# Source and queue of the activation block loads: finer first-block pieces issued from GpSimd, and the second block's token-major rows rebuilt on chip by TensorE transposes

A Trainium2 kernel in raw Bass, reviewed for correctness before it was run.

## The reference

~~~python
import math
import jax
import jax.numpy as jnp
from jax import lax
import numpy as np
D_MODEL = 2048
BATCH = 1
SEQ = 256
DEPTH = 1
ALPHA = (2.0 * DEPTH) ** 0.25
BETA = (8.0 * DEPTH) ** -0.25
LN_EPS = 1e-5
RMS_EPS = 1e-6
HG_DK = 128
HG_DV = 128
HG_HEADS = D_MODEL // 128
HG_WIDTH = HG_HEADS * HG_DK
HG_CHUNK = 64
AT_DH = 128
AT_HEADS = D_MODEL // 128
AT_WIDTH = AT_HEADS * AT_DH
KV_RANK = D_MODEL // 8
IDX_HEADS = 16
IDX_DIM = 128
TOPK_MAX = 256
Q_BLOCK = 128
REL_BUCKETS = 32
REL_MAX_DIST = 128
MEM_LEN = 256
MEM_HEADS = 4
MEM_DH = D_MODEL // MEM_HEADS
PEER_HEADS = 8
PEER_NKEYS = 128
PEER_N = PEER_NKEYS * PEER_NKEYS
PEER_DKEY = 256
PEER_TOPK = 16
PEER_BLOCK = 128
IN_SIZES = (HG_WIDTH, HG_WIDTH, HG_WIDTH, HG_WIDTH, AT_WIDTH, KV_RANK, IDX_HEADS * IDX_DIM, IDX_DIM, IDX_HEADS, D_MODEL, D_MODEL)
IN_COLS = sum(IN_SIZES)
kernel_name = 'hgrn2_dsa_peer_gated_hybrid'
def layer_norm(x, g, b):
    xf = x.astype(jnp.float32)
    mu = jnp.mean(xf, axis=-1, keepdims=True)
    var = jnp.mean(jnp.square(xf - mu), axis=-1, keepdims=True)
    return ((xf - mu) * lax.rsqrt(var + LN_EPS) * g + b).astype(x.dtype)
def rms_norm(x, g):
    xf = x.astype(jnp.float32)
    return (xf * lax.rsqrt(jnp.mean(xf * xf, axis=-1, keepdims=True) + RMS_EPS) * g).astype(x.dtype)
def split_columns(t, sizes):
    idx, acc = [], 0
    for s in sizes[:-1]:
        acc += s
        idx.append(acc)
    return jnp.split(t, idx, axis=-1)
def t5_bucket(dist):
    max_exact = REL_BUCKETS // 2
    d = jnp.maximum(dist, 0)
    large = max_exact + (jnp.log(jnp.maximum(d, 1).astype(jnp.float32) / max_exact)
                         / math.log(REL_MAX_DIST / max_exact) * (REL_BUCKETS - max_exact)).astype(jnp.int32)
    large = jnp.minimum(large, REL_BUCKETS - 1)
    return jnp.where(d < max_exact, d, large)
def hgrn2_branch(q, f_raw, i, g_out, lb, norm_g):
    B, S, _ = q.shape
    C = HG_CHUNK
    N = S // C
    f = lb + (1.0 - lb) * jax.nn.sigmoid(f_raw.astype(jnp.float32))
    log_f = jnp.log(f)
    k = 1.0 - f
    def heads(t, d):
        return t.astype(jnp.float32).reshape(B, N, C, HG_HEADS, d).transpose(0, 3, 1, 2, 4)
    qh, kh, vh, gl = heads(q, HG_DK), heads(k, HG_DK), heads(i, HG_DV), heads(log_f, HG_DK)
    G = jnp.cumsum(gl, axis=3)
    G_last = G[:, :, :, -1:, :]
    G_ref = G[:, :, :, C // 2 - 1:C // 2, :]
    a = jnp.einsum('bhnik,bhnjk->bhnij', qh * jnp.exp(G - G_ref), kh * jnp.exp(G_ref - G))
    a = jnp.where(jnp.tril(jnp.ones((C, C), dtype=bool)), a, 0.0)
    o_intra = jnp.einsum('bhnij,bhnjv->bhniv', a, vh)
    q_dec = qh * jnp.exp(G)
    k_dec = kh * jnp.exp(G_last - G)
    chunk_decay = jnp.exp(G_last[:, :, :, 0, :])
    def step(state, xs):
        qd, kd, vc, dec = xs
        o = jnp.einsum('bhik,bhkv->bhiv', qd, state)
        state = dec[..., None] * state + jnp.einsum('bhjk,bhjv->bhkv', kd, vc)
        return state, o
    s0 = jnp.zeros((B, HG_HEADS, HG_DK, HG_DV), jnp.float32)
    mv = lambda t: jnp.moveaxis(t, 2, 0)
    _, o_inter = lax.scan(step, s0, (mv(q_dec), mv(k_dec), mv(vh), mv(chunk_decay)))
    o = o_intra + jnp.moveaxis(o_inter, 0, 2)
    o = o.transpose(0, 2, 3, 1, 4).reshape(B, S, HG_HEADS, HG_DV)
    o = rms_norm(o, norm_g.reshape(HG_HEADS, HG_DV).astype(jnp.float32))
    o = o.reshape(B, S, HG_WIDTH) * jax.nn.silu(g_out.astype(jnp.float32))
    return o.astype(q.dtype)
def dsa_branch(q, ckv, iq, ik, iw, kv_norm_g, ik_norm_g, ik_norm_b, w_uk, w_uv, rel_bias):
    B, S, _ = q.shape
    K = min(TOPK_MAX, S // 4)
    nb = S // Q_BLOCK
    ckv = rms_norm(ckv, kv_norm_g)
    ik = layer_norm(ik, ik_norm_g, ik_norm_b)
    q = q.reshape(B, S, AT_HEADS, AT_DH)
    q_lat = jnp.einsum('bshd,hrd->bshr', q, w_uk) * AT_DH ** -0.5
    iq = iq.reshape(B, S, IDX_HEADS, IDX_DIM)
    iw = iw * IDX_HEADS ** -0.5
    key_pos = jnp.arange(S, dtype=jnp.int32)
    def blocks(t):
        return jnp.moveaxis(t.reshape(B, nb, Q_BLOCK, *t.shape[2:]), 1, 0)
    def one_block(args):
        q_lat_b, iq_b, iw_b, start = args
        t_pos = start + jnp.arange(Q_BLOCK, dtype=jnp.int32)
        s_idx = jnp.einsum('bqhd,bsd->bqhs', iq_b, ik) * IDX_DIM ** -0.5
        score = jnp.einsum('bqhs,bqh->bqs', jax.nn.relu(s_idx), iw_b).astype(jnp.float32)
        score = jnp.where(key_pos[None, :] <= t_pos[:, None], score, -jnp.inf)
        _, sel = lax.top_k(score, K)
        valid = sel <= t_pos[None, :, None]
        c_sel = jax.vmap(lambda c, idx: c[idx])(ckv, sel)
        logits = jnp.einsum('bqhr,bqkr->bqhk', q_lat_b, c_sel).astype(jnp.float32)
        bias = rel_bias[t5_bucket(t_pos[None, :, None] - sel)]
        logits = logits + jnp.moveaxis(bias, -1, 2).astype(jnp.float32)
        logits = jnp.where(valid[:, :, None, :], logits, -jnp.inf)
        p = jax.nn.softmax(logits, axis=-1).astype(c_sel.dtype)
        o_lat = jnp.einsum('bqhk,bqkr->bqhr', p, c_sel)
        return jnp.einsum('bqhr,hrd->bqhd', o_lat, w_uv)
    starts = jnp.arange(nb, dtype=jnp.int32) * Q_BLOCK
    o = lax.map(one_block, (blocks(q_lat), blocks(iq), blocks(iw), starts))
    return jnp.moveaxis(o, 0, 1).reshape(B, S, AT_WIDTH)
def memory_cross_attention(x, mem, w_q, w_k, w_v, w_o):
    B, S, D = x.shape
    M = mem.shape[1]
    q = (x @ w_q).reshape(B, S, MEM_HEADS, MEM_DH)
    k = (mem @ w_k).reshape(B, M, MEM_HEADS, MEM_DH)
    v = (mem @ w_v).reshape(B, M, MEM_HEADS, MEM_DH)
    logits = jnp.einsum('bshd,bmhd->bhsm', q, k).astype(jnp.float32) * MEM_DH ** -0.5
    p = jax.nn.softmax(logits, axis=-1).astype(v.dtype)
    o = jnp.einsum('bhsm,bmhd->bshd', p, v).reshape(B, S, D)
    return o @ w_o
def peer_ffn(x, w_query, sub_keys, expert_u, expert_v):
    B, S, D = x.shape
    T = B * S
    xt = x.reshape(T, D)
    q = (xt @ w_query).reshape(T, PEER_HEADS, 2, PEER_DKEY // 2)
    s = jnp.einsum('thpd,hpnd->thpn', q, sub_keys).astype(jnp.float32)
    v_half, i_half = lax.top_k(s, PEER_TOPK)
    cand = v_half[:, :, 0, :, None] + v_half[:, :, 1, None, :]
    cand_idx = i_half[:, :, 0, :, None] * PEER_NKEYS + i_half[:, :, 1, None, :]
    top_s, top_pos = lax.top_k(cand.reshape(T, PEER_HEADS, -1), PEER_TOPK)
    experts = jnp.take_along_axis(cand_idx.reshape(T, PEER_HEADS, -1), top_pos, axis=-1)
    gate = jax.nn.softmax(top_s, axis=-1).astype(x.dtype)
    E = PEER_HEADS * PEER_TOPK
    nb = T // PEER_BLOCK
    def one_block(args):
        xb, eb, gb = args
        h = jax.nn.gelu(jnp.einsum('td,ted->te', xb, expert_u[eb]), approximate=False)
        return jnp.einsum('te,ted->td', gb * h, expert_v[eb])
    y = lax.map(one_block, (xt.reshape(nb, PEER_BLOCK, D), experts.reshape(nb, PEER_BLOCK, E),
                            gate.reshape(nb, PEER_BLOCK, E)))
    return y.reshape(B, S, D)
def setup_inputs(seed: int = 0) -> dict:
    key = jax.random.key(seed)
    ks = jax.random.split(key, 32)
    L, D = DEPTH, D_MODEL
    nrm = lambda k, shape, s: jax.random.normal(k, shape, jnp.float32) * s
    return {
        'x': nrm(ks[0], (BATCH, SEQ, D), 1.0),
        'mem': nrm(ks[1], (BATCH, MEM_LEN, D), 1.0),
        'w_in': nrm(ks[2], (L, D, IN_COLS), D ** -0.5),
        'lb_logits': nrm(ks[3], (L + 1, HG_WIDTH), 0.1),
        'hg_norm_g': 1.0 + nrm(ks[4], (L, HG_WIDTH), 0.02),
        'kv_norm_g': 1.0 + nrm(ks[5], (L, KV_RANK), 0.02),
        'ik_norm_g': 1.0 + nrm(ks[6], (L, IDX_DIM), 0.02),
        'ik_norm_b': nrm(ks[7], (L, IDX_DIM), 0.02),
        'w_uk': nrm(ks[8], (L, AT_HEADS, KV_RANK, AT_DH), KV_RANK ** -0.5),
        'w_uv': nrm(ks[9], (L, AT_HEADS, KV_RANK, AT_DH), KV_RANK ** -0.5 * BETA),
        'rel_bias': nrm(ks[10], (REL_BUCKETS, AT_HEADS), 0.5),
        'w_branch_a': nrm(ks[11], (L, HG_WIDTH, D), HG_WIDTH ** -0.5 * BETA),
        'w_branch_b': nrm(ks[12], (L, AT_WIDTH, D), AT_WIDTH ** -0.5 * BETA),
        'w_mix_out': nrm(ks[13], (L, D, D), D ** -0.5 * BETA),
        'ln1_g': 1.0 + nrm(ks[14], (L, D), 0.02),
        'ln1_b': nrm(ks[15], (L, D), 0.02),
        'w_cq': nrm(ks[16], (L, D, D), D ** -0.5),
        'w_ck': nrm(ks[17], (L, D, D), D ** -0.5),
        'w_cv': nrm(ks[18], (L, D, D), D ** -0.5 * BETA),
        'w_co': nrm(ks[19], (L, D, D), D ** -0.5 * BETA),
        'ln2_g': 1.0 + nrm(ks[20], (L, D), 0.02),
        'ln2_b': nrm(ks[21], (L, D), 0.02),
        'w_pq': nrm(ks[22], (L, D, PEER_HEADS * PEER_DKEY), D ** -0.5),
        'peer_keys': nrm(ks[23], (L, PEER_HEADS, 2, PEER_NKEYS, PEER_DKEY // 2), (PEER_DKEY // 2) ** -0.5),
        'peer_u': nrm(ks[24], (L, PEER_N, D), D ** -0.5),
        'peer_v': nrm(ks[25], (L, PEER_N, D), BETA),
        'ln3_g': 1.0 + nrm(ks[26], (L, D), 0.02),
        'ln3_b': nrm(ks[27], (L, D), 0.02),
    }
def reference(x, mem, w_in, lb_logits, hg_norm_g, kv_norm_g, ik_norm_g, ik_norm_b, w_uk, w_uv,
              rel_bias, w_branch_a, w_branch_b, w_mix_out, ln1_g, ln1_b, w_cq, w_ck, w_cv, w_co,
              ln2_g, ln2_b, w_pq, peer_keys, peer_u, peer_v, ln3_g, ln3_b):
    lower_bounds = jnp.cumsum(jax.nn.softmax(lb_logits.astype(jnp.float32), axis=0), axis=0)
    h = x
    for l in range(DEPTH):
        proj = h @ w_in[l]
        hq, hf, hi, hg, aq, ackv, aiq, aik, aiw, gate_a, gate_b = split_columns(proj, IN_SIZES)
        ya = hgrn2_branch(hq, hf, hi, hg, lower_bounds[l], hg_norm_g[l]) @ w_branch_a[l]
        yb = dsa_branch(aq, ackv, aiq, aik, aiw, kv_norm_g[l], ik_norm_g[l], ik_norm_b[l],
                        w_uk[l], w_uv[l], rel_bias) @ w_branch_b[l]
        mix = (jax.nn.sigmoid(gate_a) * ya + jax.nn.sigmoid(gate_b) * yb) @ w_mix_out[l]
        h = layer_norm(ALPHA * h + mix, ln1_g[l], ln1_b[l])
        ca = memory_cross_attention(h, mem, w_cq[l], w_ck[l], w_cv[l], w_co[l])
        h = layer_norm(ALPHA * h + ca, ln2_g[l], ln2_b[l])
        ff = peer_ffn(h, w_pq[l], peer_keys[l], peer_u[l], peer_v[l])
        h = layer_norm(ALPHA * h + ff, ln3_g[l], ln3_b[l])
    return h
_drawn_inputs = setup_inputs
def setup_inputs(seed=0):
    import zlib
    import numpy as np
    out = dict(_drawn_inputs(seed))
    spreads = {}
    factors = {'hg_norm_g': 5.447,
     'kv_norm_g': 8.0,
     'ik_norm_g': 5.139,
     'ik_norm_b': 6.561,
     'ln3_g': 2.897,
     'ln3_b': 2.826}
    for name, (base, spread) in spreads.items():
        noise = np.random.default_rng([zlib.crc32(name.encode()), seed]).standard_normal(out[name].shape)
        drawn = base * np.exp(spread * noise) if base else spread * noise
        out[name] = jnp.asarray(drawn.astype(out[name].dtype))
    for name, factor in factors.items():
        out[name] = (out[name] * factor).astype(out[name].dtype)
    return out
~~~

## The kernel before

This version passed the check below.

Parts that the change does not touch are left out, as marked.

~~~python
import math
from contextlib import ExitStack
import numpy as np
import concourse.bass as bass
from concourse import mybir
F32 = mybir.dt.float32
U32 = mybir.dt.uint32
ALU = mybir.AluOpType
ACT = mybir.ActivationFunctionType
AX = mybir.AxisListType
P = 128
D = 2048
SEQ = 256
TB = SEQ // P
KT = D // P
UN = 256
UPM = D // UN
DEPTH = 1
ALPHA = (2.0 * DEPTH) ** 0.25
LN_EPS = 1e-5
RMS_EPS = 1e-6
HEADS = 16
PAIRS = HEADS // 2
CHUNK = 64
NCH = SEQ // CHUNK
AT_DH = 128
IDX_DIM = 128
TOPK = min(256, SEQ // 4)
REL_BUCKETS = 32
REL_MAX_DIST = 128
MEM_HEADS = 4
MEM_DH = D // MEM_HEADS
PEER_HEADS = 8
NKEYS = 128
PK = 16
NE = PEER_HEADS * PK
BATCH = 4
BATCHES = NE // BATCH
PIECES = 4
QUADS = HEADS // 4
RING = 3
SLOTS = 6
HALF = 56
FIRST = 72
SOON = 78
GATED = 118
BEGUN = 12
VECTOR_AT = ((0, 64), (32, 96))
SCORES = SLOTS + 2 * RING
OPEN, SHUT = 46, 18
MASKED = -1e30
TAKEN = -3e38
C_HQ, C_HF, C_HI, C_HG, C_AQ = 0, D, 2 * D, 3 * D, 4 * D
C_CKV = 5 * D
C_IQ = C_CKV + 256
C_IK = C_IQ + D
IK_COLS = IDX_DIM + HEADS
C_GA = C_IK + IK_COLS
C_GB = C_GA + D
U_CKV, U_IK = 0, 1
U_HG = 2
U_CK = U_HG + 4 * PAIRS
U_IQ = U_CK + UPM
U_GA = U_IQ + UPM
U_AQ = U_GA + 2 * UPM
U_WB = U_AQ + 2 * UPM
U_MIX = U_WB + UPM
U_CV = U_MIX + UPM
U_CQ = U_CV + UPM
U_CO = U_CQ + UPM
U_PQ = U_CO + UPM
UNITS = U_PQ + UPM
SPARSE = (("AQ", 0), ("AQ", 1), ("GB", 0), ("AQ", 2), ("GB", 1), ("AQ", 3), ("GB", 2), ("GB", 3))
# ... lines 74 to 85 left out
PLACE = {key: n for n, key in enumerate(load_order())}
LOADS = len(PLACE)
# ... lines 88 to 93 left out
def steps_in_order():
    order = []
    for tb in range(TB):
        if tb == 0:
            order.append((0, "S0", 0))
# ... lines 99 to 116 left out
KV_AT = [[sparse_unit("AQ", 2), sparse_unit("AQ", 3), sparse_unit("GB", 2) + 1],
         [sparse_unit(name, j) + 1 for name, j in SPARSE[2:]]]
STEP = {s: n for n, s in enumerate(steps_in_order())}
# ... lines 120 to 127 left out
def arrivals():
# ... lines 129 to 137 left out
    for e in range(NE):
        order.append(("U", NE + e))
        upto = min(SOON + 4 + 4 * (e + 1) // 3, TB * NE)
        order += [("V", s) for s in range(done, upto)]
        done = upto
    order += [("V", s) for s in range(done, TB * NE)]
    return order, late
ARRIVALS, LATE = arrivals()
RING_FREE = (LATE - 2, LATE, LATE + 4)
# ... lines 147 to 160 left out
ROWS = row_buffers()
LAST_SCORES = [row for row in ARRIVALS if ROWS[row][0] == SCORES][-1]
def group(tb):
    return 4 // (tb + 1)
K_ID, K_MEAN, K_AMASK, K_RESET, K_CAUS, K_IOTA = 0, 128, 256, 384, 896, 1280
K_ALPHA = 1296
K_END = 1424
# ... lines 168 to 192 left out
def trunk_layer(nc, x_tok, x_cols, mem_cols, units, const, hits, rel_bias, lb_logits, hg_norm, ln2_cols, kv_g, ik_g, ik_b,
                w_ukv, keys_cols, ln_rows, peer_u, peer_v, rb_scratch, out):
    kc_scratch = nc.dram_tensor("kc_scratch", (P, 4096), F32, kind="Internal").ap()
    vc_scratch = nc.dram_tensor("vc_scratch", (P, 4096), F32, kind="Internal").ap()
    with ExitStack() as ctx:
        def sem(name):
            return ctx.enter_context(nc.semaphore(name))
        SIZE = 53200
        arena = ctx.enter_context(nc.sbuf_tensor("arena", [P, SIZE], F32))
# ... lines 202 to 209 left out
        W = [inside(w_ring, 4096 * s, 4096) for s in range(RING)]
        rows_area = take(SLOTS * D)
        C = take(K_END)
        R_X, R_O, R_M, R_B, H0, H1, acc = (take(D) for _ in range(7))
        S = take(8192)
        scores = take(D)
# ... lines 216 to 220 left out
        stats = take(96)
        gates = [take(NE) for _ in range(TB)]
        experts = [take(NE).bitcast(U32) for _ in range(TB)]
        v16 = take(32)
        i16 = take(32).bitcast(U32)
# ... lines 226 to 230 left out
        idxh = take(2 * PK)
        dots = [take(NE) for _ in range(TB)]
        h_tok = [H0, H1]
        xt = R_X
        oh = gate_b = h_t = R_O
        mix = oc_t = keys_t = R_M
        mix_t = R_O
        ob_t = R_B
        states = H1
        mem_t = inside(rows_area, 0, 4096)
        kc_t = inside(rows_area, 4096, 4096)
# ... lines 242 to 286 left out
        cmax, cneg, csum, crec = (inside(small, 132 + n, 1) for n in range(4))
        ln2_g, ln2_b = inside(small, 136, KT), inside(small, 152, KT)
        warm = inside(small, 168, 1)
        g8 = inside(small, 176, 8)
        PS = ctx.enter_context(nc.psum_tensor("PS", [P, 8, 512], F32))
        PJ = [PS[:, b, :] for b in range(4)]
        B = [PS[:, 4 + b, :] for b in range(4)]
# ... lines 294 to 306 left out
        def halves(region, i, n):
            return region.rearrange("p (k c) -> p k c", k=KT)[:, i * KT // 2:(i + 1) * KT // 2, n * P:(n + 1) * P]
        def packed(region):
            return region.rearrange("p (k c) -> p k c", k=KT // 2)
        def kv_place(name, j, f, t):
            if name == "CK":
# ... lines 313 to 323 left out
        proj_done = sem("proj_done")
        evac_done = sem("evac_done")
        act_chain, dve_chain = sem("act_chain"), sem("dve_chain")
        const_in, mem_in, row_in, rb_in, rb_out = (
            sem(n) for n in ("const_in", "mem_in", "row_in", "rb_in", "rb_out"))
        norm_rows_in = [sem(f"norm_rows_in{n}") for n in range(TB)]
        ln_in = [sem(f"ln_in{n}") for n in range(TB)]
        x_in = [sem(f"x_in{n}") for n in range(PIECES)]
        w0_in = [sem(f"w0_in{n}") for n in range(PIECES - 1)]
        x1_in = sem("x1_in")
        th_in = [sem(f"th_in{n}") for n in range(2)]
        ukv_in = [sem(f"ukv_in{n}") for n in range(2)]
        xtok_in = [sem(f"xtok_in{n}") for n in range(TB)]
        keys_in, fin_in, out_done, ln2c_in = (sem(n) for n in ("keys_in", "fin_in", "out_done", "ln2c_in"))
        kept_out = sem("kept_out")
        kv_head_in = [sem(f"kv_head_in{n}") for n in range(2)]
        f_ready, lf_ready, g_ready, ex_ready, qk_ready = (sem(n) for n in ("f_ready", "lf_ready", "g_ready", "ex_ready", "qk_ready"))
        kd_ps, kd_sb, at_ps, at_sb, u_ps, st_sb, ot_ps, sq_sb, ms_ps, rs_sb, t2_done, gate_rd, oh_done = (
            sem(n) for n in ("kd_ps", "kd_sb", "at_ps", "at_sb", "u_ps", "st_sb", "ot_ps", "sq_sb", "ms_ps", "rs_sb",
                             "t2_done", "gate_rd", "oh_done"))
        ss_done, mv_done, rn_done, cn_done, cn_ps, cn_sb, eps_set, rb_ps, rb_sb = (
            sem(n) for n in ("ss_done", "mv_done", "rn_done", "cn_done", "cn_ps", "cn_sb", "eps_set", "rb_ps", "rb_sb"))
        lbe_done, lbd_done = sem("lbe_done"), sem("lbd_done")
        sidx_ps, relu_sb, acc_done, sel_done = (sem(n) for n in ("sidx_ps", "relu_sb", "acc_done", "sel_done"))
        mixa_done, mixb_done = sem("mixa_done"), sem("mixb_done")
# ... lines 349 to 368 left out
        def _(sp):
# ... lines 370 to 391 left out
                        sp.dma_start(row_vectors[norm][c % 2][place:place + 1, :],
                                     ln_rows[2 * norm + n:2 * norm + n + 1, c * 512:(c + 1) * 512]).then_inc(vec_in, 16)
            def load_kept(m):
                if m < 2:
                    sp.wait_ge(mixb_done, 8)
                else:
                    sp.wait_ge(co_ps, MEM_HEADS + m - 1)
                there = kv_head[m % 2]
                sp.dma_start(there[:, 0:1024], kc_scratch[:, m * 1024:(m + 1) * 1024]).then_inc(kv_head_in[m % 2], 16)
                sp.dma_start(there[:, 1024:2048], vc_scratch[:, m * 1024:(m + 1) * 1024]).then_inc(kv_head_in[m % 2], 16)
            x_block = x_cols.rearrange("p (k t) -> p k t", k=KT)
            for n in range(PIECES):
                ks = slice(n * KT // PIECES, (n + 1) * KT // PIECES)
                cols = slice(n * 4096 // PIECES, (n + 1) * 4096 // PIECES)
                sp.dma_start(xt.rearrange("p (k t) -> p k t", k=KT)[:, ks, :], x_block[:, ks, 0:P]).then_inc(x_in[n], 16)
                sp.dma_start(W[0][:, cols], units[U_CKV][:, cols]).then_inc(w_landed[0] if n == PIECES - 1 else w0_in[n], 16)
            for tb, u in load_order():
                if (tb, u) != (0, U_CKV):
                    load_unit(tb, u)
                if tb == 0 and u == U_HG + 1:
                    sp.dma_start(C, const).then_inc(const_in, 16)
                if u == U_GA + 6:
                    sp.wait_ge(ot_ps, QUADS * (tb + 1))
                    for pair in range(2):
                        load_low_rank(tb, pair)
                    if tb == 1:
                        sp.dma_start(H1, x_tok[:, D:2 * D]).then_inc(xtok_in[1], 16)
                if u == (sparse_unit("AQ", 1) if tb else sparse_unit("AQ", 0)) + 1:
                    for g in range(2):
                        load_bias(tb, g)
                if tb == 0 and u in KV_AT[0]:
                    j = KV_AT[0].index(u)
                    sp.wait_ge(kv_ps, j + 1)
                    for pair in range(2 * j + 2, 2 * j + 4):
                        load_low_rank(tb, pair)
                    if j < 2:
                        load_bias(tb, j + 2)
                if tb == 1 and u in KV_AT[1]:
                    pair = 2 + KV_AT[1].index(u)
# ... lines 431 to 433 left out
                if tb == 0 and u == U_WB + 2:
                    sp.dma_start(xt.rearrange("p (k t) -> p k t", k=KT), x_block[:, :, P:2 * P]).then_inc(x1_in, 16)
                if tb == 0 and u == U_CQ + 2:
                    sp.dma_start(row_kv, kv_g.partition_broadcast(P)).then_inc(norm_rows_in[1], 16)
# ... lines 438 to 451 left out
                    sp.wait_ge(proj_done, computed(tb, U_CO + UPM - 1))
                    sp.dma_start(keys_t, keys_cols).then_inc(keys_in, 16)
            sp.wait_ge(h_final, 2)
            load_vectors(2)
            for tb in range(TB):
                done = acc if tb == 0 else fin_x
                for c in range(4):
                    sp.wait_ge(fin_done, 4 * tb + c + 1)
                    sp.dma_start(out[tb][:, c * 512:(c + 1) * 512], done[:, c * 512:(c + 1) * 512]).then_inc(out_done, 16)
            sp.wait_ge(out_done, 16 * 4 * TB)
        @block.gpsimd
        def _(pool):
            nc.gpsimd.memset(eps_ln, LN_EPS).then_inc(eps_set, 1)
            nc.gpsimd.memset(eps_rms, RMS_EPS).then_inc(eps_set, 1)
            pool.wait_ge(x_in[PIECES - 1], 16)
            pool.dma_start(lbr, lb_logits).then_inc(row_in, 16)
            pool.dma_start(hgn, hg_norm).then_inc(row_in, 16)
            pool.dma_start(inside(small, 136, 2 * KT), ln2_cols).then_inc(ln2c_in, 16)
            pool.dma_start(row_kv, kv_g.partition_broadcast(P)).then_inc(norm_rows_in[0], 16)
            pool.dma_start(row_ikg, ik_g.partition_broadcast(P)).then_inc(norm_rows_in[0], 16)
            pool.dma_start(row_ikb, ik_b.partition_broadcast(P)).then_inc(norm_rows_in[0], 16)
            pool.dma_start(table[0:32, 0:384], hits).then_inc(rb_in, 16)
            pool.dma_start(table[0:32, 384:400], rel_bias).then_inc(rb_in, 16)
            pool.wait_ge(evac_done, evacuated(0, "F", 2))
            pool.dma_start(mem_t, mem_cols).then_inc(mem_in, 16)
            pool.wait_ge(rb_sb, 1)
            for n in range(UPM):
                pool.wait_ge(evac_done, evacuated(0, "CK", n))
                pool.dma_start(rb_scratch[:, n * 16:(n + 1) * 16, :],
                               table[0:16, 512:896].unsqueeze(1).to_broadcast([16, 16, 384])).then_inc(rb_out, 16)
            pool.dma_start(H0, x_tok[:, 0:D]).then_inc(xtok_in[0], 16)
            pool.dma_start(kc_scratch, kc_t).then_inc(kept_out, 16)
            for n in range(2):
                if n:
                    pool.wait_ge(h_done, 1)
                else:
                    pool.wait_ge(mixb_done, 4)
                pool.dma_start(ln_g[0], ln_rows[2 * n].partition_broadcast(P)).then_inc(ln_in[0], 16)
                pool.dma_start(ln_b[0], ln_rows[2 * n + 1].partition_broadcast(P)).then_inc(ln_in[0], 16)
                if n == 0:
                    pool.wait_ge(evac_done, evacuated(0, "CV", UPM - 1))
                    for b in range(2):
                        pool.dma_start(vc_scratch.rearrange("p (m b x) -> p b m x", m=MEM_HEADS, b=2)[:, b],
# ... lines 495 to 497 left out
            def gather(kind, s):
# ... lines 499 to 502 left out
                if before is None:
                    if b == SCORES:
                        pool.wait_ge(chosen, PEER_HEADS)
                    elif b >= SLOTS:
                        pool.wait_ge(proj_done, max(p for p in range(LOADS) if p % RING == (b - SLOTS) // 2) + 1)
                elif before[0] == "U":
                    pool.wait_ge(dot_done, before[1] + 1)
                elif on_vector(before[1]):
                    pool.wait_ge(v_summed, summed_to(before[1]))
                else:
# ... lines 513 to 520 left out
        def _(pe):
            mm = nc.tensor.matmul
            def unit(tb, u, step, at, rows, act_t, width=P, halves=(0, 1), ks=range(KT), inputs=None, cols=UN):
                p, s = PLACE[tb, u], STEP[step]
                w, bank = W[p % RING], PJ[s % 4]
                parts = 2 if not rows or width > P else 1
                for n in [n for n in halves if n < parts]:
                    if n == 0 and ks[0] == 0:
                        if p:
                            pe.wait_ge(w_landed[p % RING], 16 * (p // RING + 1))
                        if at == 0 and s >= 4:
                            pe.wait_ge(evac_done, bank_free(s))
                    for k in ks if n == halves[0] else range(KT):
                        if inputs and n == 0:
                            inputs(k)
# ... lines 536 to 539 left out
                        else:
                            lhs = w[:, k * UN + n * P:k * UN + (n + 1) * P]
                            rhs = act_t[:, k * width:(k + 1) * width]
                            first = at + n * width
                        ins = mm(bank[:, first:first + rhs.shape[1]], lhs, rhs, start=k == 0, stop=k == KT - 1)
                    if n == parts - 1 and k == KT - 1:
                        ins.then_inc(proj_done, 1)
            def unit_begun(tb, u, step, at, ks, act_t, inputs=None):
                p, s = PLACE[tb, u], STEP[step]
                w = W[p % RING]
                if ks[0] == 0:
                    pe.wait_ge(w_landed[p % RING], 16 * (p // RING + 1))
                    if at == 0:
                        pe.wait_ge(evac_done, s - 3)
                for k in ks:
                    if inputs:
                        inputs(k)
                    mm(PJ[s % 4][:, at:at + UN], act_t[:, k * P:(k + 1) * P], w[:, k * UN:(k + 1) * UN],
                       start=(at, k) == (0, 0), stop=k == BEGUN - 1, skip_group_check=True)
            def unit_ended(tb, u, step, at, act_t):
                p, s = PLACE[tb, u], STEP[step]
                w = W[p % RING]
                for k in range(BEGUN, KT):
                    ins = mm(PJ[s % 4][:, at:at + UN], act_t[:, k * P:(k + 1) * P], w[:, k * UN:(k + 1) * UN],
                             start=False, stop=k == KT - 1, skip_group_check=True)
                ins.then_inc(proj_done, 1)
            def pair(tb, u, step, rows, act_t, inputs=None):
                unit(tb, u, step, 0, rows, act_t, inputs=inputs)
                unit(tb, u + 1, step, UN, rows, act_t)
            def product(name, w, x, bank, start):
                for k in range(KT // 2):
                    lhs, rhs = (x[:, k, :], w[:, k, :]) if name == "CV" else (w[:, k, :], x[:, k, :])
                    ins = mm(bank[:, 0:P], lhs, rhs, start=start and k == 0, stop=k == KT // 2 - 1, skip_group_check=True)
                return ins
            def seven(name, j):
# ... lines 575 to 608 left out
            def first_pieces(k):
                if k % (KT // PIECES) == 0:
                    piece = k // (KT // PIECES)
                    pe.wait_ge(x_in[piece], 16)
                    pe.wait_ge(w_landed[0] if piece == PIECES - 1 else w0_in[piece], 16)
            def second_block(k):
                if k == 0:
# ... lines 616 to 658 left out
                width = 512 // n
                for h in range(lo, hi):
                    o = (h - lo) * width
                    ins = mm(B[2 + g % 2][:, o:o + width], iq[:, h * P:(h + 1) * P], ik_t[:, 0:width], start=True, stop=True)
                ins.then_inc(sidx_ps, 1)
            def keys_values(tb, g):
                n, g_all = group(tb), groups_before(tb) + g
                for pair_n in range(2 * g, 2 * g + 2) if tb == 0 else (g,):
                    pe.wait_ge(ukv_in[pair_n % 2], 16 * (tb * 4 + pair_n // 2 + 1))
                if g:
                    pe.wait_ge(ob_sb, g_all)
                    pe.wait_ge(kv_sb, 2 * g_all)
                width = 512 // n
                for hh in range(n):
                    w = wukv[hh // 2] if tb == 0 else wukv[g % 2]
                    for rc in range(2):
                        mm(B[0][:, hh * width:(hh + 1) * width], w[:, rc * 256 + hh % 2 * P:rc * 256 + (hh % 2 + 1) * P],
                           ckv_t[:, rc * 256:rc * 256 + width], start=rc == 0, stop=rc == 1)
                for part in range(2):
                    w = wukv[part] if tb == 0 else wukv[g % 2]
                    keys = 0 if tb == 0 else part * P
                    for rc in range(2):
                        ins = mm(B[1][:, part * 256:(part + 1) * 256], ckv_t[:, rc * 256 + keys:rc * 256 + keys + P],
                                 w[:, 512 + rc * 256:512 + (rc + 1) * 256], start=rc == 0, stop=rc == 1)
                ins.then_inc(kv_ps, 1)
# ... lines 684 to 715 left out
            def sparse_pair(tb, i):
                name, j = SPARSE[i]
                for n in range(4):
                    u, at, step = sparse_unit(name, j) + n // 2, n // 2 * UN, (tb, name, j)
                    if name == "GB":
                        unit(tb, u, step, at, True, xt, ks=range(n % 2 * KT // 2, (n % 2 + 1) * KT // 2))
                    else:
                        unit(tb, u, step, at, False, xt, halves=(n % 2,))
                    if tb == 0 and (i, n) in first_block:
                        act, g = first_block[i, n]
                        act(0, g)
                    elif tb == 1 and i:
                        (keys_values, logits, turn_probs, attend)[n](1, i - 1)
            def spread_row(row, banks):
                norm, n = divmod(row, 2)
                if n == 0:
                    pe.wait_ge(vec_in, 128 * (norm + 1))
                pe.wait_ge(lnrow_sb, 4 * row)
                for c in range(4):
                    at = slice(VECTOR_AT[n][c // 2], VECTOR_AT[n][c // 2] + 1)
                    ins = mm(banks[c], mean_m[at, :], row_vectors[norm][c % 2][at, :], start=True, stop=True)
                ins.then_inc(lnrow_ps, 1)
            def turn_mix(tb, j):
                pe.wait_ge(mixb_done, 4 * tb + j + 1)
                for k in range(4):
                    ins = transpose(B[j][:, k * P:(k + 1) * P], mix[:, (4 * j + k) * P:(4 * j + k + 1) * P])
                ins.then_inc(mixt_ps, 1)
            def turn_h(tb, q):
                pe.wait_ge(h_done, tb + 1)
                for k in range(4):
                    ins = transpose(B[q][:, k * P:(k + 1) * P], h_tok[tb][:, (4 * q + k) * P:(4 * q + k + 1) * P])
                ins.then_inc(tr_ps, 1)
            def turn_scaled(tb, q):
                pe.wait_ge(unit_var, 4 * tb + q + 1)
                for k in range(4):
# ... lines 751 to 792 left out
            def latents(tb):
                unit(tb, U_CKV, (tb, "S0", 0), 0, True, xt, inputs=second_block if tb else first_pieces)
            def index_keys(tb):
                unit(tb, U_IK, (tb, "S0", 0), UN, True, xt, cols=IK_COLS)
            def trunk(tb):
                first = tb * QUADS
# ... lines 799 to 801 left out
                for j in range(QUADS):
                    for n, name in enumerate(("F", "Q", "I", "G")):
                        pair(tb, U_HG + 8 * j + 2 * n, (tb, name, j), name == "I", xt)
                        if j:
                            hg_steps[n](first + j - 1)
                        elif name == "I":
                            if tb == 0:
                                pe.wait_ge(rb_in, 32)
# ... lines 810 to 822 left out
                            hg_steps[j - 1](QUADS - 1)
                for j in range(4):
                    pair(tb, U_IQ + 2 * j, (tb, "IQ", j), False, xt)
                    if tb:
                        hg_steps[j](2 * QUADS - 1)
                for j in range(4):
                    for n, name in enumerate(("GA", "WA")):
                        if (j, n) == (0, 1):
                            pe.wait_ge(oh_done, QUADS * (tb + 1))
                        pair(tb, U_GA + 4 * j + 2 * n, (tb, name, j), True, oh if n else xt)
                        if 2 * j + n < 4 * (tb + 1):
                            index_scores(tb, 2 * j + n)
                for i in range(len(SPARSE)):
                    sparse_pair(tb, i)
                early = range(12)
                late = range(12, KT)
                last = 4 * (tb + 1) - 1
                first = (tb, "WB", 0)
                if tb:
                    keys_values(1, last)
                    unit_begun(1, U_WB, first, 0, range(6), ob_t)
                    logits(1, last)
                    unit_begun(1, U_WB, first, 0, range(6, BEGUN), ob_t)
                    unit_begun(1, U_WB + 1, first, UN, range(6), ob_t)
                    turn_probs(1, last)
# ... lines 848 to 902 left out
                pe.wait_ge(co_sb, 4 * tb + last)
                unit(tb, U_CO, (tb, "CO", 0), 0, True, oc_t, ks=early)
                cross_turn(tb, last)
                cross_out(tb, last)
                pe.wait_ge(co_sb, 4 * tb + last + 1)
                unit(tb, U_CO, (tb, "CO", 0), 0, True, oc_t, ks=late)
                unit(tb, U_CO + 1, (tb, "CO", 0), UN, True, oc_t)
                for j in range(1, 4):
# ... lines 911 to 937 left out
            for s in range(SOON, TB * NE):
                tb, e = divmod(s, NE)
                Y = PJ if tb else B
# ... lines 941 to 954 left out
        def _(act):
            chain = Chain(act, act_chain)
            fn = nc.scalar.activation
            def mark(ins, s, value):
                ins.then_inc(s, 1)
                act.wait_ge(s, value)
            def evacuate(tb, name, j, dst, src, how=ACT.Copy, scale=1.0):
                mark(fn(dst, src, how, scale=scale), evac_done, evacuated(tb, name, j))
            def gelu(n):
# ... lines 964 to 966 left out
            def low_rank_out(tb):
# ... lines 968 to 970 left out
                bank = bank_of(tb, "S0", 0)
                chain.link(fn(ckv, bank[:, 0:256], ACT.Copy))
                evacuate(tb, "S0", 0, ikw[:, 0:IK_COLS], bank[:, 256:256 + IK_COLS])
            def norms(tb):
# ... lines 975 to 986 left out
            def turned_keys(tb):
                act.wait_ge(cn_ps, tb + 1)
                keys = slice(tb * P, (tb + 1) * P)
                chain.link(fn(ckv_t.rearrange("p (c n) -> p c n", c=2)[:, :, keys], B[0][:, 0:256].rearrange("p (c n) -> p c n", c=2),
                              ACT.Copy))
                mark(fn(ik_t[:, keys], B[0][:, 256:256 + P], ACT.Copy), cn_sb, tb + 1)
            def decayed_keys(q):
                act.wait_ge(kd_ps, q)
                mark(fn(a_kd, B[0], ACT.Copy), kd_sb, q)
            def squares(q):
                act.wait_ge(ot_ps, q)
# ... lines 998 to 1065 left out
            def part_copy(name, j, part):
# ... lines 1067 to 1071 left out
                dst, src = ((part_1, bank_q), (part_5, bank_r), (part_q, bank_q))[part]
                fn(dst, src[:, 0:P], ACT.Copy).then_inc(part_out, 1)
            def seven_out(name, j, copied=0):
                n, u = nth_seven(name, j), {"CK": U_CK, "CV": U_CV}[name] + j
# ... lines 1076 to 1101 left out
            def probs_out(tb, g):
                g_all = groups_before(tb) + g
                act.wait_ge(pt_ps, g_all + 1)
                if g:
                    act.wait_ge(ob_ps, g_all)
                mark(fn(pt, B[3], ACT.Copy), pt_sb, g_all + 1)
            def attended_out(tb, g):
                lo, hi = in_head(tb, g)
                g_all = groups_before(tb) + g
                act.wait_ge(ob_ps, g_all + 1)
                mark(fn(ob_t[:, lo * P:hi * P], B[0][:, 0:(hi - lo) * P], ACT.Copy), ob_sb, g_all + 1)
            def q_out(tb, j):
                act.wait_ge(proj_done, computed(tb, sparse_unit("AQ", j) + 1))
                if j >= 2:
                    act.wait_ge(lg_ps, groups_before(tb) + (j - 1) * (tb + 1))
                elif j == 0:
                    act.wait_ge(mixa_done, 4 * (tb + 1))
                evacuate(tb, "AQ", j, aq[j % 2], bank_of(tb, "AQ", j), scale=AT_DH ** -0.5)
# ... lines 1120 to 1151 left out
            def mix_turned(tb, j):
                act.wait_ge(mixt_ps, 4 * tb + j + 1)
                mark(fn(mix_t[:, j * 512:(j + 1) * 512], B[j], ACT.Copy), mixt_sb, 4 * tb + j + 1)
            def rows_out(tb, name, which, j):
                u = {"MIX": U_MIX, "CO": U_CO}[name]
# ... lines 1157 to 1161 left out
            def row_out(row, banks):
                act.wait_ge(lnrow_ps, row + 1)
                for c in range(4):
                    fn(spread_rows[row][:, c * 512:(c + 1) * 512], banks[c], ACT.Copy, scale=float(P)).then_inc(lnrow_sb, 1)
            def rstd(tb):
                if tb == 0:
# ... lines 1168 to 1173 left out
            def turned_out(tb, q):
                act.wait_ge(tr_ps, 4 * tb + q + 1)
                mark(fn(h_t[:, q * 512:(q + 1) * 512], B[q], ACT.Copy), tr_sb, 4 * tb + q + 1)
            def cross_exps(tb, m):
                act.wait_ge(cl_rd, 4 * tb + m + 1)
# ... lines 1179 to 1181 left out
            def cross_turned(tb, m):
                act.wait_ge(ct_ps, 4 * tb + m + 1)
                if m:
                    act.wait_ge(co_ps, 4 * tb + m)
                mark(fn(ptc, B[1][:, 0:256], ACT.Copy), ct_sb, 4 * tb + m + 1)
            def cross_attended(tb, m):
                act.wait_ge(co_ps, 4 * tb + m + 1)
                mark(fn(oc_t[:, m * 512:(m + 1) * 512], B[2], ACT.Copy), co_sb, 4 * tb + m + 1)
            def cq_out(tb, m):
                act.wait_ge(proj_done, computed(tb, U_CQ + 2 * m + 1))
# ... lines 1192 to 1216 left out
            def trunk(tb):
# ... lines 1218 to 1246 left out
                for j in range(4):
                    for n in range(2):
                        s = 2 * j + n
                        act.wait_ge(proj_done, computed(tb, U_GA + 4 * j + 2 * n + 1))
                        if n == 0:
                            if j == 0:
                                act.wait_ge(oh_done, QUADS * (tb + 1))
                            elif j >= 2:
                                act.wait_ge(mixa_done, 4 * tb + j - 1)
                            evacuate(tb, "GA", j, ga[j % 2], bank_of(tb, "GA", j), ACT.Sigmoid)
                        else:
                            if j >= 2:
                                act.wait_ge(mixa_done, 4 * tb + j - 1)
                            evacuate(tb, "WA", j, yb[j % 2], bank_of(tb, "WA", j))
                        if s < 4 * (tb + 1):
                            relu_out(tb, s)
                sparse_out(tb, 0)
                if tb == 0:
                    sparse_first()
                else:
                    sparse_second()
                for j in range(4):
                    act.wait_ge(proj_done, computed(tb, U_WB + 2 * j + 1))
                    if j >= 2:
                        act.wait_ge(mixb_done, 4 * tb + j - 1)
                    evacuate(tb, "WB", j, yb[j % 2], bank_of(tb, "WB", j))
                    if j:
                        mix_turned(tb, j - 1)
                mix_turned(tb, 3)
# ... lines 1276 to 1321 left out
            def weigh_row(s):
                tb, e = divmod(s, NE)
                gh = gates[tb][:, e:e + 1]
                if tb:
                    hg = dots[1][:, e:e + 1]
                    act.wait_ge(dot_done, s + 1)
                    chain.link(fn(hg, hg, ACT.Gelu))
                    mark(fn(gh, gh, ACT.Copy, scale=hg), gh_done, e + 1)
                if not on_vector(s):
                    n = used_to(s)
                    if n > 4:
                        act.wait_ge(v_used, n - 4)
                    mark(fn(diag[:, n % 4 * P:(n % 4 + 1) * P], ident, ACT.Copy, scale=gh), diag_done, n)
            act.wait_ge(gated, 2)
            act.wait_ge(h_final, 2)
# ... lines 1337 to 1343 left out
            act.wait_ge(weighed, 2)
            for s in range(NE, TB * NE):
                if s == NE + PK:
                    act.wait_ge(var3_done, 1)
# ... lines 1348 to 1353 left out
        def _(dve):
# ... lines 1355 to 1374 left out
            def gate(n):
                cols = slice(HALF, NE) if n else slice(0, HALF)
                dve.wait_ge(gelu_done, n + 1)
                mark(v.tensor_tensor(gates[0][:, cols], gates[0][:, cols], dots[0][:, cols], ALU.mult), gated, n + 1)
# ... lines 1379 to 1395 left out
            def choose(tb, k):
# ... lines 1397 to 1413 left out
                link(v.reduce_sum(idxh, eq.rearrange("p (r a) -> p r a", a=PK), AX.X))
                cols = slice(k * PK, (k + 1) * PK)
                link(v.tensor_tensor(gates[tb][:, cols], top_s, top_s[:, 0:1].to_broadcast([P, PK]), ALU.subtract))
                mark(v.scalar_tensor_tensor(experts[tb][:, cols], idxh[:, 0:PK], float(NKEYS), idxh[:, PK:2 * PK],
# ... lines 1418 to 1653 left out
            def trunk(tb):
# ... lines 1655 to 1692 left out
                        next_biases(tb, g + 1)
                    if tb:
                        turn(4)
                if tb:
                    turn(4)
                for j in range(4):
                    dve.wait_ge(evac_done, evacuated(tb, "WB", j))
                    cols = slice(j * 512, (j + 1) * 512)
                    link(v.tensor_tensor(yb[j % 2], gate_b[:, cols], yb[j % 2], ALU.mult))
                    mark(v.tensor_tensor(mix[:, cols], mix[:, cols], yb[j % 2], ALU.add), mixb_done, 4 * tb + j + 1)
                    if tb:
                        turn(4)
                dve.wait_ge(xtok_in[tb], 16)
                for j in range(4):
                    if tb == 0 and j == 3:
                        sum_weights("CV", 0)
                    add_residual(tb, "MIX", 0, j)
                    if tb and j < 3:
                        turn(4)
                first_norm(tb)
                if tb == 0:
                    combine("CV", 0, (2,))
                    for j in range(1, UPM):
                        sum_weights("CV", j)
                        combine("CV", j)
# ... lines 1718 to 1745 left out
            def last_norm(tb, banks, done):
# ... lines 1747 to 1752 left out
                for c in range(4):
                    cols = slice(c * 512, (c + 1) * 512)
                    link(v.scalar_tensor_tensor(done[:, cols], parts[c], mv3[:, 0:1], fin_g[:, cols], ALU.subtract, ALU.mult))
                dve.wait_ge(root3_done, tb + 1)
                link(v.reciprocal(rs3, rs3))
                for c in range(4):
                    cols = slice(c * 512, (c + 1) * 512)
                    mark(v.scalar_tensor_tensor(done[:, cols], done[:, cols], rs3, fin_b[:, cols], ALU.mult, ALU.add),
                         fin_done, 4 * tb + c + 1)
            for kind, s in ARRIVALS[LATE:]:
# ... lines 1763 to 1767 left out
                else:
# ... lines 1769 to 1773 left out
                    if on_vector(s):
                        add_row(s)
            dve.wait_ge(v_used, used_to(TB * NE - 1))
            last_norm(1, PJ, fin_x)
def columns(a):
    return a.reshape(a.shape[0], KT, P).transpose(2, 1, 0).reshape(P, KT * a.shape[0])
def as_units(w):
    n = w.shape[1] // UN
    return w.reshape(KT, P, n, UN).transpose(2, 1, 0, 3).reshape(n, P, KT * UN)
def kernel(**inputs):
    import concourse.bacc as bacc
# ... lines 1785 to 1805 left out
    arrays = {
        "x_tok": x.reshape(TB, P, D).transpose(1, 0, 2).reshape(P, TB * D),
        "x_cols": columns(x),
        "mem_cols": columns(mem),
        "units": np.stack(order),
# ... lines 1811 to 1814 left out
        "hg_norm": a["hg_norm_g"][0].reshape(HEADS, P).T,
        "ln2_cols": np.concatenate([a[n][0].reshape(KT, P).T for n in ("ln2_g", "ln2_b")], axis=1),
        "kv_g": a["kv_norm_g"][0],
        "ik_g": a["ik_norm_g"][0],
# ... lines 1819 to 1827 left out
    args = [nc.dram_tensor(n, v.shape, mybir.dt.from_np(v.dtype), kind="ExternalInput").ap() for n, v in arrays.items()]
    rb_scratch = nc.dram_tensor("rb_scratch", (HEADS, P, 384), F32, kind="Internal").ap()
    out = nc.dram_tensor("out", (TB, P, D), F32, kind="ExternalOutput").ap()
# ... lines 1831 to 1834 left out
~~~

## The change

The start of the kernel should be shorter. The first block of `xt` is issued from the GpSimd queue while SP issues only the first weight unit, and both are cut into eight pieces so that TensorE can begin after a smaller transfer. The second block's residual input no longer comes from DRAM a second time: `xt` already holds it in transposed form, so four groups of transposes go through two idle PSUM banks and ScalarE copies them into `H1`. New semaphores `xrow_ps` and `xrow_sb` order the transposes, the copies, the next users of the banks and the residual add.

~~~diff
--- before.py
+++ after.py
@@ -35,9 +35,9 @@
 PK = 16
 NE = PEER_HEADS * PK
 BATCH = 4
 BATCHES = NE // BATCH
-PIECES = 4
+PIECES = 8
 QUADS = HEADS // 4
 RING = 3
 SLOTS = 6
 HALF = 56
@@ -332,9 +332,10 @@
         w0_in = [sem(f"w0_in{n}") for n in range(PIECES - 1)]
         x1_in = sem("x1_in")
         th_in = [sem(f"th_in{n}") for n in range(2)]
         ukv_in = [sem(f"ukv_in{n}") for n in range(2)]
-        xtok_in = [sem(f"xtok_in{n}") for n in range(TB)]
+        xtok_in = sem("xtok_in")
+        xrow_ps, xrow_sb = sem("xrow_ps"), sem("xrow_sb")
         keys_in, fin_in, out_done, ln2c_in = (sem(n) for n in ("keys_in", "fin_in", "out_done", "ln2c_in"))
         kept_out = sem("kept_out")
         kv_head_in = [sem(f"kv_head_in{n}") for n in range(2)]
         f_ready, lf_ready, g_ready, ex_ready, qk_ready = (sem(n) for n in ("f_ready", "lf_ready", "g_ready", "ex_ready", "qk_ready"))
@@ -400,11 +401,9 @@
                 sp.dma_start(there[:, 0:1024], kc_scratch[:, m * 1024:(m + 1) * 1024]).then_inc(kv_head_in[m % 2], 16)
                 sp.dma_start(there[:, 1024:2048], vc_scratch[:, m * 1024:(m + 1) * 1024]).then_inc(kv_head_in[m % 2], 16)
             x_block = x_cols.rearrange("p (k t) -> p k t", k=KT)
             for n in range(PIECES):
-                ks = slice(n * KT // PIECES, (n + 1) * KT // PIECES)
                 cols = slice(n * 4096 // PIECES, (n + 1) * 4096 // PIECES)
-                sp.dma_start(xt.rearrange("p (k t) -> p k t", k=KT)[:, ks, :], x_block[:, ks, 0:P]).then_inc(x_in[n], 16)
                 sp.dma_start(W[0][:, cols], units[U_CKV][:, cols]).then_inc(w_landed[0] if n == PIECES - 1 else w0_in[n], 16)
             for tb, u in load_order():
                 if (tb, u) != (0, U_CKV):
                     load_unit(tb, u)
@@ -413,10 +412,8 @@
                 if u == U_GA + 6:
                     sp.wait_ge(ot_ps, QUADS * (tb + 1))
                     for pair in range(2):
                         load_low_rank(tb, pair)
-                    if tb == 1:
-                        sp.dma_start(H1, x_tok[:, D:2 * D]).then_inc(xtok_in[1], 16)
                 if u == (sparse_unit("AQ", 1) if tb else sparse_unit("AQ", 0)) + 1:
                     for g in range(2):
                         load_bias(tb, g)
                 if tb == 0 and u in KV_AT[0]:
@@ -460,11 +457,15 @@
                     sp.dma_start(out[tb][:, c * 512:(c + 1) * 512], done[:, c * 512:(c + 1) * 512]).then_inc(out_done, 16)
             sp.wait_ge(out_done, 16 * 4 * TB)
         @block.gpsimd
         def _(pool):
+            x_block = x_cols.rearrange("p (k t) -> p k t", k=KT)
+            for n in range(PIECES):
+                ks = slice(n * KT // PIECES, (n + 1) * KT // PIECES)
+                pool.dma_start(xt.rearrange("p (k t) -> p k t", k=KT)[:, ks, :], x_block[:, ks, 0:P]).then_inc(x_in[n], 16)
+            pool.wait_ge(x_in[PIECES - 1], 16)
             nc.gpsimd.memset(eps_ln, LN_EPS).then_inc(eps_set, 1)
             nc.gpsimd.memset(eps_rms, RMS_EPS).then_inc(eps_set, 1)
-            pool.wait_ge(x_in[PIECES - 1], 16)
             pool.dma_start(lbr, lb_logits).then_inc(row_in, 16)
             pool.dma_start(hgn, hg_norm).then_inc(row_in, 16)
             pool.dma_start(inside(small, 136, 2 * KT), ln2_cols).then_inc(ln2c_in, 16)
             pool.dma_start(row_kv, kv_g.partition_broadcast(P)).then_inc(norm_rows_in[0], 16)
@@ -478,9 +479,9 @@
             for n in range(UPM):
                 pool.wait_ge(evac_done, evacuated(0, "CK", n))
                 pool.dma_start(rb_scratch[:, n * 16:(n + 1) * 16, :],
                                table[0:16, 512:896].unsqueeze(1).to_broadcast([16, 16, 384])).then_inc(rb_out, 16)
-            pool.dma_start(H0, x_tok[:, 0:D]).then_inc(xtok_in[0], 16)
+            pool.dma_start(H0, x_tok[:, 0:D]).then_inc(xtok_in, 16)
             pool.dma_start(kc_scratch, kc_t).then_inc(kept_out, 16)
             for n in range(2):
                 if n:
                     pool.wait_ge(h_done, 1)
@@ -667,8 +668,10 @@
                     pe.wait_ge(ukv_in[pair_n % 2], 16 * (tb * 4 + pair_n // 2 + 1))
                 if g:
                     pe.wait_ge(ob_sb, g_all)
                     pe.wait_ge(kv_sb, 2 * g_all)
+                elif tb:
+                    pe.wait_ge(xrow_sb, 4)
                 width = 512 // n
                 for hh in range(n):
                     w = wukv[hh // 2] if tb == 0 else wukv[g % 2]
                     for rc in range(2):
@@ -734,8 +737,14 @@
                 for c in range(4):
                     at = slice(VECTOR_AT[n][c // 2], VECTOR_AT[n][c // 2] + 1)
                     ins = mm(banks[c], mean_m[at, :], row_vectors[norm][c % 2][at, :], start=True, stop=True)
                 ins.then_inc(lnrow_ps, 1)
+            def turn_x(j):
+                if j >= 2:
+                    pe.wait_ge(xrow_sb, j - 1)
+                for k in range(4):
+                    ins = transpose(B[j % 2][:, k * P:(k + 1) * P], xt[:, (4 * j + k) * P:(4 * j + k + 1) * P])
+                ins.then_inc(xrow_ps, 1)
             def turn_mix(tb, j):
                 pe.wait_ge(mixb_done, 4 * tb + j + 1)
                 for k in range(4):
                     ins = transpose(B[j][:, k * P:(k + 1) * P], mix[:, (4 * j + k) * P:(4 * j + k + 1) * P])
@@ -831,8 +840,10 @@
                             pe.wait_ge(oh_done, QUADS * (tb + 1))
                         pair(tb, U_GA + 4 * j + 2 * n, (tb, name, j), True, oh if n else xt)
                         if 2 * j + n < 4 * (tb + 1):
                             index_scores(tb, 2 * j + n)
+                    if tb:
+                        turn_x(j)
                 for i in range(len(SPARSE)):
                     sparse_pair(tb, i)
                 early = range(12)
                 late = range(12, KT)
@@ -1259,8 +1270,11 @@
                                 act.wait_ge(mixa_done, 4 * tb + j - 1)
                             evacuate(tb, "WA", j, yb[j % 2], bank_of(tb, "WA", j))
                         if s < 4 * (tb + 1):
                             relu_out(tb, s)
+                    if tb:
+                        act.wait_ge(xrow_ps, j + 1)
+                        mark(fn(H1[:, j * 512:(j + 1) * 512], B[j % 2], ACT.Copy), xrow_sb, j + 1)
                 sparse_out(tb, 0)
                 if tb == 0:
                     sparse_first()
                 else:
@@ -1701,9 +1715,12 @@
                     link(v.tensor_tensor(yb[j % 2], gate_b[:, cols], yb[j % 2], ALU.mult))
                     mark(v.tensor_tensor(mix[:, cols], mix[:, cols], yb[j % 2], ALU.add), mixb_done, 4 * tb + j + 1)
                     if tb:
                         turn(4)
-                dve.wait_ge(xtok_in[tb], 16)
+                if tb:
+                    dve.wait_ge(xrow_sb, 4)
+                else:
+                    dve.wait_ge(xtok_in, 16)
                 for j in range(4):
                     if tb == 0 and j == 3:
                         sum_weights("CV", 0)
                     add_residual(tb, "MIX", 0, j)
~~~

## The check

The check is the build for the chip, then a run in the instruction-level simulator with its race detector on. The run must end, and the outputs must be finite and agree with the reference within bounds. The ways it can end:

A. it passes
B. a data race: two accesses to the same memory (SBUF, PSUM or DRAM) that nothing orders, a PSUM bank conflict among them
C. a semaphore race: a wait that different increments can meet, or an increment or clear that is not ordered with a wait and can change what the wait sees
D. deadlock or hang: instructions wait on each other for ever, whether the build finds the cycle, the simulator stops, or the run times out
E. NaN or inf turns up in an output or on the way
F. wrong values: finite, but they differ from the reference by more than the check allows
G. a read of memory that was never written or still holds another tile's data, or an access out of bounds
H. the build refuses the kernel: no space, an operand or instruction that the hardware rules do not allow, or a check of the builder such as low-precision accumulation
I. the chip stops the program with an error

## The review, before the run

**H1, shared with `states`.** This is the riskiest buffer. The removed DMA wrote `H1` after SP had waited for `ot_ps` to reach 8.
- ScalarE now writes it after `act.wait_ge(xrow_ps, j + 1)`. The transposes that raise `xrow_ps` follow, in PE order, every matmul that read the states.
- ScalarE has also passed `act.wait_ge(ot_ps, q)` for the last quad, and `act.wait_ge(oh_done, QUADS * (tb + 1))` before GA 0. The new order is at least as strong as the old one.
- The reader is the residual add on VectorE, which now waits `xrow_sb` at 4. Nothing else should need `H1` in between, because the old code had already filled it by then.

**Banks B[0] and B[1].** `turn_x(j)` uses `B[j % 2]`.
- Before `turn_x(0)`, PE has waited `oh_done` at 8 ahead of WA 0. That lies behind the last recurrent quad and its evacuations.
- The key transposes in `B[0]` must have been copied out before `index_scores` could read `ik_t`. Those scores use `B[2 + g % 2]`, so they do not collide with the transposes.
- Reuse: `turn_x(2)` waits `xrow_sb` at 1 and `turn_x(3)` waits it at 2. These are the copies from `B[0]` and `B[1]` respectively.
- The next user is `keys_values(1, 0)`, reached from `sparse_pair(1, 1)`. It had no bank wait for `g == 0`, and the new `elif tb: pe.wait_ge(xrow_sb, 4)` closes that. Later groups wait on `ob_sb` and `kv_sb` as before.

**Counts.** `xrow_ps` gets four increments, one per `turn_x`, all in block 1, and the waits are 1 to 4. `xrow_sb` gets four increments from ScalarE alone, and `mark` waits for each one. `xtok_in` is now one semaphore with one DMA of 16 and one wait at 16, taken only for block 0.

**Deadlock.** In trip j, ScalarE blocks on `xrow_ps` after it has evacuated GA j and WA j and done both relus.
- Before `turn_x(j)`, PE needs PJ banks from four steps earlier and relus from two groups earlier. ScalarE supplied both in earlier program order.
- `turn_x(2)` needs the copy of trip 0. VectorE does not wait on `xrow_sb` until the mix residual, so no cycle appears.

**Layout.** `columns` puts `x[t, k*128+p]` at row p, column t of chunk k, and the second load takes tokens 128 to 255. Transposing chunk 4j+k into columns `k*P` of the bank gives token-major features `(4j+k)*128` onward. `H1[:, j*512:(j+1)*512]` is therefore exact. The dtypes are fp32 throughout.

**Validity of `xt` in block 1.** The `x1_in` load is waited in `second_block`. The GB units still read `xt` after the last `turn_x`, so it has not been overwritten.

**Eight pieces.** `KT // PIECES` is 2, so `first_pieces` waits at every even k. A weight piece is 512 columns, which is two chunks of 256. `w0_in` has seven entries, and piece 7 uses `w_landed[0]`. Each x piece has its own semaphore of 16.

**Queue move.** SP's later overwrite of `xt` is ordered after the GpSimd loads: PE waits all eight `x_in`, then raises `proj_done`, on which SP's ring waits. The epsilon memsets now come after the x wait, but x depends on nothing, so the `eps_set` waiters are only delayed.

**Resources.** Nine more semaphores are needed. About seventy are visible in the shown declarations, against the 256 on the core, of which some are reserved. The GpSimd DMAs are plain copies with 512-byte source runs, within descriptor limits.

**Least trusted place.** The early use of `B[0]` and `B[1]` at `turn_x(0)` deserves the least trust, because parts of the recurrent steps are not shown. A VectorE read of one of those banks after `oh_done` would be a conflict. The old `keys_values(1, 0)` also wrote both banks with no wait of its own, and a late state update would already have raced with the old `H1` load.

A 87%, B 5%, C 1%, D 2%, E 1%, F 2%, G 1%, H 1%, I 0%.

Forecast: A

## The result

The version passed the check. It also gave the right result on a Trainium2 chip.

## An earlier try

An earlier version of this change failed with a data race:

~~~text
PsumBankConflict: PSUM bank conflict (core 0): PE WRITE(PS) and the earlier Activation READ(PS) both use PSUM bank 4, partitions 0-31, and nothing orders them: the earlier instruction is Activation instruction #337 and engine PE is only synchronized with Activation instructions through #336. Two engines may not access one 2048-byte PSUM bank within the same 32-partition quadrant at the same time, reads included and whether or not their bytes overlap (here partitions 0-127 on Activation and 0-127 on PE): the bank is one single-ported RAM per partition and the hardware does not arbitrate. On trn2 the NEFF runs to completion and NRT reports TRAINIUM_NC_ERROR_TYPE_PSUM_COLLISION (NRT_EXEC_COMPLETED_WITH_ERR, code 1004), a colliding read can return corrupted data and a colliding Activation or DVE write is mostly dropped; measured for every pairing of a PE write, an Activation read or write and a DVE read or write in one block, clean across quadrants and across banks. Order the two with a semaphore wait, or put them on different banks. (neuron-cc's scheduler fences such pairs, in a pass concourse does not run; Tile serializes the accesses to each PSUM bank.)
[cut]
~~~

From that version to this one:

~~~diff
--- before.py
+++ after.py
@@ -30,19 +30,19 @@
 REL_MAX_DIST = 128
 MEM_HEADS = 4
 MEM_DH = D // MEM_HEADS
 PEER_HEADS = 8
 NKEYS = 128
 PK = 16
 NE = PEER_HEADS * PK
 BATCH = 4
 BATCHES = NE // BATCH
-PIECES = 4
+PIECES = 8
 QUADS = HEADS // 4
 RING = 3
 SLOTS = 6
 HALF = 56
 FIRST = 72
 SOON = 78
 GATED = 118
 BEGUN = 12
 VECTOR_AT = ((0, 64), (32, 96))
@@ -396,21 +396,19 @@
                 if m < 2:
                     sp.wait_ge(mixb_done, 8)
                 else:
                     sp.wait_ge(co_ps, MEM_HEADS + m - 1)
                 there = kv_head[m % 2]
                 sp.dma_start(there[:, 0:1024], kc_scratch[:, m * 1024:(m + 1) * 1024]).then_inc(kv_head_in[m % 2], 16)
                 sp.dma_start(there[:, 1024:2048], vc_scratch[:, m * 1024:(m + 1) * 1024]).then_inc(kv_head_in[m % 2], 16)
             x_block = x_cols.rearrange("p (k t) -> p k t", k=KT)
             for n in range(PIECES):
-                ks = slice(n * KT // PIECES, (n + 1) * KT // PIECES)
                 cols = slice(n * 4096 // PIECES, (n + 1) * 4096 // PIECES)
-                sp.dma_start(xt.rearrange("p (k t) -> p k t", k=KT)[:, ks, :], x_block[:, ks, 0:P]).then_inc(x_in[n], 16)
                 sp.dma_start(W[0][:, cols], units[U_CKV][:, cols]).then_inc(w_landed[0] if n == PIECES - 1 else w0_in[n], 16)
             for tb, u in load_order():
                 if (tb, u) != (0, U_CKV):
                     load_unit(tb, u)
                 if tb == 0 and u == U_HG + 1:
                     sp.dma_start(C, const).then_inc(const_in, 16)
                 if u == U_GA + 6:
                     sp.wait_ge(ot_ps, QUADS * (tb + 1))
                     for pair in range(2):
@@ -454,21 +452,25 @@
             load_vectors(2)
             for tb in range(TB):
                 done = acc if tb == 0 else fin_x
                 for c in range(4):
                     sp.wait_ge(fin_done, 4 * tb + c + 1)
                     sp.dma_start(out[tb][:, c * 512:(c + 1) * 512], done[:, c * 512:(c + 1) * 512]).then_inc(out_done, 16)
             sp.wait_ge(out_done, 16 * 4 * TB)
         @block.gpsimd
         def _(pool):
+            x_block = x_cols.rearrange("p (k t) -> p k t", k=KT)
+            for n in range(PIECES):
+                ks = slice(n * KT // PIECES, (n + 1) * KT // PIECES)
+                pool.dma_start(xt.rearrange("p (k t) -> p k t", k=KT)[:, ks, :], x_block[:, ks, 0:P]).then_inc(x_in[n], 16)
+            pool.wait_ge(x_in[PIECES - 1], 16)
             nc.gpsimd.memset(eps_ln, LN_EPS).then_inc(eps_set, 1)
             nc.gpsimd.memset(eps_rms, RMS_EPS).then_inc(eps_set, 1)
-            pool.wait_ge(x_in[PIECES - 1], 16)
             pool.dma_start(lbr, lb_logits).then_inc(row_in, 16)
             pool.dma_start(hgn, hg_norm).then_inc(row_in, 16)
             pool.dma_start(inside(small, 136, 2 * KT), ln2_cols).then_inc(ln2c_in, 16)
             pool.dma_start(row_kv, kv_g.partition_broadcast(P)).then_inc(norm_rows_in[0], 16)
             pool.dma_start(row_ikg, ik_g.partition_broadcast(P)).then_inc(norm_rows_in[0], 16)
             pool.dma_start(row_ikb, ik_b.partition_broadcast(P)).then_inc(norm_rows_in[0], 16)
             pool.dma_start(table[0:32, 0:384], hits).then_inc(rb_in, 16)
             pool.dma_start(table[0:32, 384:400], rel_bias).then_inc(rb_in, 16)
             pool.wait_ge(evac_done, evacuated(0, "F", 2))
@@ -661,18 +663,20 @@
                     ins = mm(B[2 + g % 2][:, o:o + width], iq[:, h * P:(h + 1) * P], ik_t[:, 0:width], start=True, stop=True)
                 ins.then_inc(sidx_ps, 1)
             def keys_values(tb, g):
                 n, g_all = group(tb), groups_before(tb) + g
                 for pair_n in range(2 * g, 2 * g + 2) if tb == 0 else (g,):
                     pe.wait_ge(ukv_in[pair_n % 2], 16 * (tb * 4 + pair_n // 2 + 1))
                 if g:
                     pe.wait_ge(ob_sb, g_all)
                     pe.wait_ge(kv_sb, 2 * g_all)
+                elif tb:
+                    pe.wait_ge(xrow_sb, 4)
                 width = 512 // n
                 for hh in range(n):
                     w = wukv[hh // 2] if tb == 0 else wukv[g % 2]
                     for rc in range(2):
                         mm(B[0][:, hh * width:(hh + 1) * width], w[:, rc * 256 + hh % 2 * P:rc * 256 + (hh % 2 + 1) * P],
                            ckv_t[:, rc * 256:rc * 256 + width], start=rc == 0, stop=rc == 1)
                 for part in range(2):
                     w = wukv[part] if tb == 0 else wukv[g % 2]
                     keys = 0 if tb == 0 else part * P
~~~

## Why

**Leaving the borrowed banks.** `turn_x(j)` writes `B[j % 2]`, so trips 0 and 2 use `B[0]` and trips 1 and 3 use `B[1]`. By `B = [PS[:, 4 + b, :] for b in range(4)]` these are PSUM banks 4 and 5. ScalarE reads each back into `H1` and raises `xrow_sb` once per trip.

Inside `turn_x`, the highest wait is `pe.wait_ge(xrow_sb, j - 1)` at `j = 3`, which is 2. That covers the copies of trips 0 and 1 only. TensorE's next writes to the same banks in the printed code are in `keys_values(1, 0)`, called from `sparse_pair(1, 1)`. Its older bank waits, on `ob_sb` and `kv_sb`, stand under `if g:`, so group 0 skipped them.

The earlier try decides this place. It had the transposes and copies but no wait there, and it stopped on a TensorE write to PSUM bank 4 unordered against an earlier Activation read. The only ScalarE reads of bank 4 that the change adds are trips 0 and 2, and trip 0 is covered by the wait at 1. That points to the copy of trip 2 against the first matmuls of `keys_values(1, 0)`.

The passing version adds `elif tb: pe.wait_ge(xrow_sb, 4)`. Its other differences from that try move the first-block x loads to GpSimd and set `PIECES` to 8; neither orders TensorE after a ScalarE copy. A wait at 3 would cover bank 4 and leave the trip-3 copy of bank 5 against the `B[1]` matmuls of the same call (not run).

**Reuse among the transposes.** Trip 2 waits for copy 0 and trip 3 for copy 1. Each wait names the last copy out of the bank that the trip overwrites. The waits of `index_scores` before it are not printed and may already give that order, since relus of trip `j - 1` follow the copy of trip `j - 2` on ScalarE; what a smaller count would do is open (not run).

**Entering the banks.** `turn_x(0)` follows `pe.wait_ge(oh_done, QUADS * (tb + 1))` in TensorE order. The clean run shows that earlier readers of banks 4 and 5 are ordered before it. The printed code does not show every wait that does so.

**H1.** It is also `states`. The old DMA waited for `ot_ps` at 8. The copies now wait for `xrow_ps`, raised by transposes that come after the last recurrent steps in TensorE order, and ScalarE has itself waited for `oh_done` at 8. The reader is held by `dve.wait_ge(xrow_sb, 4)`. VectorE's earlier `evac_done` waits for WB also come after all four copies in ScalarE order, and `mark` waits for each copy, so this wait may not be the only thing that orders the add (not run).

**Contents of H1.** `columns` keeps feature chunk `k` as 128 rows by tokens. Four transposes per bank give features `(4j+k)*128` onward, which match `H1[:, j*512:(j+1)*512]`. The GB units still read `xt` after the last transpose, so it holds block 1 throughout.

**Pieces.** With eight pieces, `KT // PIECES` is 2, and 512 weight columns are two chunks of `UN`. The waits in `first_pieces` therefore fall on every even `k` and match both loads. Every x piece has its own semaphore.

**Two issuing queues.** The later SP load into `xt` must now follow loads from another queue. TensorE waits for all eight `x_in` before it raises the `proj_done` counts behind which later work runs.

**Not settled.** No run isolates the queue move or the piece count. No timing is shown, so whether the start became shorter is open.

## On a chip

The chip run gave the right result, so the pass carried over; the number of chip runs and the speed are not shown. That the two borrowed banks are safe at any relative timing rests on the waits in the code and the race detector, since the Trainium skill's PSUM page says a collision near the edge of the overlap can return wrong data without raising the error.

## The review in hindsight

The forecast was right. The step that decided it was following the borrowed banks to their next writer: "It had no bank wait for `g == 0`, and the new `elif tb: pe.wait_ge(xrow_sb, 4)` closes that." The earlier try failed with a conflict on bank 4 when that wait was absent, so the review closed the place that mattered.

The review put its least trust on the entry, `turn_x(0)`. That was fair: the exit was closed in this version, and the waits behind the entry lie partly in lines not shown.

Its comfort for the entry was weak, which is the one flaw: "The old `keys_values(1, 0)` also wrote both banks with no wait of its own." That call stands after all four `turn_x` calls and `sparse_pair(1, 0)` in TensorE order. Its being clean therefore does not show that a write made earlier, after WA 0, is ordered. The old `H1` load, an SP transfer, had to follow the state updates, but that does not order a TensorE write after the reads of banks 4 and 5. The support for the entry is the `oh_done` wait and, now, the clean run.

## What to carry to other kernels

When a new step borrows an idle PSUM bank, check both ends: the last accesses by other engines before it and the next accesses after it, including a first trip whose waits are guarded by `if g:`. Count which copy each wait reaches; a wait that protects reuse inside the new loop need not cover its last copies. The Trainium skill's PSUM page says to guard by bank and quadrant, so accesses by two engines to one bank and quadrant need an order even when their columns differ.
